# A change to a kernel

A Trainium2 kernel in raw Bass. Each change is traced through the code before it is run; then its result is given, and at the end why.

## The inputs

From the reference program:

~~~python
D_MODEL = 1024
BATCH = 1
SEQ = 512
DEPTH = 2
MEM_LEN = 256
EPS = 1e-6
ROPE_THETA = 500000.0
Q_BLOCK = 128
DIFF_HEADS = 8
DIFF_HEAD_DIM = 64
DIFF_V_DIM = 2 * DIFF_HEAD_DIM
DIFF_ROT_DIM = DIFF_HEAD_DIM // 4
DIFF_QK_WIDTH = DIFF_HEADS * 2 * DIFF_HEAD_DIM
DIFF_V_WIDTH = DIFF_HEADS * DIFF_V_DIM
DIFF_LAMBDA_STD = 0.1
MLA_HEADS = 8
MLA_Q_LORA = 512
MLA_KV_LORA = 256
MLA_NOPE_DIM = 64
MLA_ROPE_DIM = 32
MLA_V_DIM = 64
MLA_QK_DIM = MLA_NOPE_DIM + MLA_ROPE_DIM
MLA_V_WIDTH = MLA_HEADS * MLA_V_DIM
CROSS_HEADS = 4
CROSS_HEAD_DIM = 128
CROSS_WIDTH = CROSS_HEADS * CROSS_HEAD_DIM
N_BRANCHES = 3
FFN_HIDDEN = -(-8 * D_MODEL // (3 * 256)) * 256
IN_SIZES = (DIFF_QK_WIDTH, DIFF_QK_WIDTH, DIFF_V_WIDTH, MLA_Q_LORA, MLA_KV_LORA, MLA_ROPE_DIM, CROSS_WIDTH, N_BRANCHES * D_MODEL)
IN_COLS = sum(IN_SIZES)
IN_SPLIT_POINTS = tuple(sum(IN_SIZES[:j + 1]) for j in range(len(IN_SIZES) - 1))
kernel_name = "hybrid_diffattn_mla_memxattn_gated_trunk"
def setup_inputs(seed: int = 0) -> dict:
    key = jax.random.key(seed)
    ks = iter(jax.random.split(key, 32))
    def w(shape):
        return jax.random.normal(next(ks), shape, jnp.float32) * (shape[-2] ** -0.5)
    def gain(shape):
        return 1.0 + 0.02 * jax.random.normal(next(ks), shape, jnp.float32)
    x = jax.random.normal(next(ks), (BATCH, SEQ, D_MODEL), jnp.float32)
    mem = jax.random.normal(next(ks), (BATCH, MEM_LEN, D_MODEL), jnp.float32)
    offsets = jax.random.randint(next(ks), (BATCH, 1), 0, 1024, dtype=jnp.int32)
    positions = offsets + jnp.arange(SEQ, dtype=jnp.int32)[None, :]
    return {
        "x": x,
        "mem": mem,
        "positions": positions,
        "attn_norm_w": gain((DEPTH, D_MODEL)),
        "w_in": w((DEPTH, D_MODEL, IN_COLS)),
        "diff_lambda": DIFF_LAMBDA_STD * jax.random.normal(next(ks), (DEPTH, 4, DIFF_HEAD_DIM), jnp.float32),
        "diff_subln_w": gain((DEPTH, DIFF_V_DIM)),
        "w_o_diff": w((DEPTH, DIFF_V_WIDTH, D_MODEL)),
        "mla_q_norm_w": gain((DEPTH, MLA_Q_LORA)),
        "mla_w_uq": w((DEPTH, MLA_Q_LORA, MLA_HEADS * MLA_QK_DIM)),
        "mla_kv_norm_w": gain((DEPTH, MLA_KV_LORA)),
        "mla_w_ukv": w((DEPTH, MLA_KV_LORA, MLA_HEADS * (MLA_NOPE_DIM + MLA_V_DIM))),
        "w_o_mla": w((DEPTH, MLA_V_WIDTH, D_MODEL)),
        "mem_norm_w": gain((DEPTH, D_MODEL)),
        "w_mem_kv": w((DEPTH, D_MODEL, 2 * CROSS_WIDTH)),
        "w_o_cross": w((DEPTH, CROSS_WIDTH, D_MODEL)),
        "w_out": w((DEPTH, D_MODEL, D_MODEL)),
        "ffn_norm_w": gain((DEPTH, D_MODEL)),
        "w_gate_up": w((DEPTH, D_MODEL, 2 * FFN_HIDDEN)),
        "w_down": w((DEPTH, FFN_HIDDEN, D_MODEL)),
        "final_norm_w": gain((D_MODEL,)),
    }
def setup_inputs(seed=0):
    import zlib
    import numpy as np
    out = dict(_drawn_inputs(seed))
    spreads = {}
    factors = {'attn_norm_w': 2.793,
     'diff_subln_w': 4.478,
     'mla_q_norm_w': 8.0,
     'mla_kv_norm_w': 8.0,
     'mem_norm_w': 8.0,
     'ffn_norm_w': 2.901,
     'final_norm_w': 2.949}
    for name, (base, spread) in spreads.items():
        noise = np.random.default_rng([zlib.crc32(name.encode()), seed]).standard_normal(out[name].shape)
        drawn = base * np.exp(spread * noise) if base else spread * noise
        out[name] = __import__('jax').numpy.asarray(drawn.astype(out[name].dtype))
    for name, factor in factors.items():
        out[name] = (out[name] * factor).astype(out[name].dtype)
    return out
~~~

## The kernel

This version passes the check below. Parts that the changes do not touch are left out, as marked.

~~~python
import math
from contextlib import ExitStack
import numpy as np
import concourse.bass as bass
from concourse import mybir
F32 = mybir.dt.float32
F32R = mybir.dt.float32r
BF16 = mybir.dt.bfloat16
I32 = mybir.dt.int32
ACT = mybir.ActivationFunctionType
ALU = mybir.AluOpType
AX = mybir.AxisListType
P = 128
D = 1024
SEQ = 512
MEM = 256
# ... lines 17 to 19 left out
KD = D // P
NT = SEQ // P
NM = MEM // P
HEADS = 8
CROSS = 4
ROT_D, ROT_M = 16, 32
Q_LORA, KV_LORA = 512, 256
QT, KVT = Q_LORA // P, KV_LORA // P
# ... lines 28 to 33 stand in the diff
C_DQ, C_DK, C_DV, C_CQ, C_CKV, C_KR, C_XQ, C_GATE = 0, 1024, 2048, 3072, 3584, 3840, 3872, 4384
MASKED = -3.0e38
# ... lines 36 to 39 left out
GATES_N, GATES_A, GATES_Z, GATES_B, GATES_L = 0, 1, 4, 5, 19
NOPE, ROPE_M, V_M = 64, 32, 64
CAUSAL = NT * (NT + 1) // 2 * P
G_ATTN, G_FFN, G_MEM, G_Q, G_KV, G_SUB, G_LAM, G_N = 0, 8, 16, 24, 28, 30, 31, 32
# ... lines 44 to 47 left out
class Tally:
    def __init__(self, sem, by, before=1, **stages):
        self.sem, self.by, self.start, total = sem, by, {}, 0
        for name, (per, steps) in stages.items():
            self.start[name] = (total, per)
            total += per * steps
        self.total, self.before = total, before
    def at(self, layer, stage, step=0, k=0):
        base, per = self.start[stage]
        return layer * self.total + step * per + (self.before + base + k)
    def index(self, layer, stage, step=0, k=0):
        base, per = self.start[stage]
        return layer * self.total + step * per + (base + k)
    def end(self, layers):
# ... lines 62 to 68 stand in the diff
            return ctx.enter_context(nc.semaphore(name))
        def bank(name):
            return ctx.enter_context(nc.psum_tensor(name, [P, 512], F32))
        cursor = [(nc.sbuf_base + 2047) // 2048 * 2048]
        def here(name, shape, dt=F32):
            t = nc.alloc_sbuf_tensor_at(name, shape, dt, offset=cursor[0])
            size = int(np.prod(shape[1:])) * (2 if dt == BF16 else 4)
            cursor[0] += (size + 31) // 32 * 32
            return t
# ... lines 78 to 86 left out
        h_hi = here("h_hi", [P, KD, SEQ], F32R)
        h_lo = here("h_lo", [P, KD, SEQ], F32R)
        raw = [here(f"raw{s}", [P, KD * P]) for s in range(2)]
        w_hi = [here(f"w_hi{s}", [P, KD * P], F32R) for s in range(4)]
        w_lo = [here(f"w_lo{s}", [P, KD * P], F32R) for s in range(4)]
        tables_d = here("tables_d", [P, 2, SEQ])
        cos_d, sin_d = tables_d[:, 0, :], tables_d[:, 1, :]
        cos_m, sin_m = (here(n, [P, SEQ]) for n in ("cos_m", "sin_m"))
        x_sum_at = cursor[0]
        x_sum = here("x_sum", [P, SEQ])
        rstd_x = nc.alloc_sbuf_tensor_at("rstd_x", [P, SEQ], F32, offset=x_sum_at)
# ... lines 98 to 104 left out
        ident = here("ident", [P, P])
        ident_b = here("ident_b", [P, P], BF16)
        mask_b = here("mask_b", [P, 2, P], BF16)
        ones = here("ones", [P, P])
        ones_r = here("ones_r", [P, P], F32R)
        gains = here("gains", [P, P])
        gl = here("gl", [P, G_N])
# ... lines 112 to 117 stand in the diff
        assert cursor[0] <= nc.sbuf_usable_end, (cursor[0], nc.sbuf_usable_end)
        def at(name, offset, shape, dt=F32):
            return nc.alloc_sbuf_tensor_at(name, shape, dt, offset=base + offset)
        KB = 1024
        outs = at("outs", 0, [P, 16, SEQ])
        outs_lo = at("outs_lo", 0, [P, 16, SEQ], F32R)
# ... lines 124 to 131 stand in the diff
        cq_hi = at("cq_hi", 32 * KB, [P, QT, SEQ], F32R)
        cq_lo = at("cq_lo", 40 * KB, [P, QT, SEQ], F32R)
        ckv_hi = at("ckv_hi", 48 * KB, [P, KVT, SEQ], F32R)
        ckv_lo = at("ckv_lo", 52 * KB, [P, KVT, SEQ], F32R)
        T = 56 * KB
# ... lines 137 to 146 left out
        mkT = at("mkT", T + 34 * KB, [P, SEQ])
# ... lines 148 to 187 left out
        y_out = nc.alloc_sbuf_tensor_at("y_out", [P, NT, D], F32, offset=h_at)
        proj = [bank("proj0"), bank("proj1")]
        score = [bank("score0"), bank("score1"), bank("score2")]
        flip = [bank("flip0"), bank("flip1")]
        att = bank("att")
# ... lines 193 to 198 stand in the diff
        assert sum(per * steps for per, steps in SLOTS.values()) % 4 == 0
        slot_lo = Tally(sem("slot_lo"), "pool", 2, **SLOTS)
        slot_done = Tally(sem("slot_done"), "pe", **SLOTS)
# ... lines 202 to 212 left out
        exp_done = Tally(sem("exp_done"), "act", C=(4, CROSS), B=(12, HEADS))
        prob_ready = Tally(sem("prob_ready"), "ve", C=(1, CROSS), B=(2, HEADS))
        FLIPS = dict(C=(4, CROSS), B=(7, HEADS))
        flip_full = Tally(sem("flip_full"), "pe", **FLIPS)
        flip_hi = Tally(sem("flip_hi"), "act", **FLIPS)
        flip_read = Tally(sem("flip_read"), "ve", **FLIPS)
        ATT = dict(C=(1, CROSS), B=(2, HEADS))
        att_full = Tally(sem("att_full"), "pe", **ATT)
        att_read = Tally(sem("att_read"), "ve", **ATT)
        kv_copied = Tally(sem("kv_copied"), "act", C=(2, CROSS))
        xq_copied = Tally(sem("xq_copied"), "ve", C=(1, CROSS))
        v_copied = Tally(sem("v_copied"), "ve", B=(1, HEADS))
        GATE = dict(N=(1, 1), A=(3, 1), Z=(1, 1), B=(2, HEADS - 1), L=(5, 1))
        gate_copied = Tally(sem("gate_copied"), "act", **GATE)
        gate_stored = [Tally(sem(f"gate_stored{b}"), "act", A=((32, 16)[b], 1), Z=((0, 16)[b], 1), B=(16, HEADS - 1), L=((48, 32)[b], 1)) for b in range(2)]
# ... lines 228 to 240 stand in the diff
        SQ = dict(C=(1, CROSS), F=(4, 2), H=(2, 4))
# ... lines 242 to 253 stand in the diff
        mem_loaded = Tally(sem("mem_loaded"), "act", H=(32, 1))
        memh_hi = Tally(sem("memh_hi"), "act", N1=(KD, 1))
        memh_lo = Tally(sem("memh_lo"), "ve", N1=(KD, 1))
# ... lines 257 to 277 left out
        pre_vec, mem_stored, tables_stored, mem_scaled, rope_ready = (sem(n) for n in ("pre_vec", "mem_stored", "tables_stored", "mem_scaled", "rope_ready"))
        x_moved, x_squared, mem_copied = (sem(n) for n in ("x_moved", "x_squared", "mem_copied"))
# ... lines 280 to 293 stand in the diff
        ]
        def ring(stage, s, e=0):
            first, per = slot_done.start[stage]
            return (first + e * per + s) % 4
        def of_head(n, k):
            return ("Z", 0, (8, 0, 7)[k]) if n == 0 else ("B", n - 1, (0, 1, 3)[k])
        V, Q, K = range(3)
# ... lines 301 to 317 left out
        def _(sp):
# ... lines 319 to 322 left out
            def slot(l, stage, step, s, *parts):
                sp.wait_ge(slot_lo.sem, slot_lo.at(l, stage, step, s - 1))
                assert len(parts) == 2
                half = ring(stage, s, step if stage == "B" else 0) % 2
                for col, src in parts:
                    n, width = src.shape[1], src.shape[2]
                    sp.dma_start(raw[half][:, col:col + n * width].rearrange("p (k n) -> p k n", k=n),
                                 src).then_inc(raw_full[half], 16)
            def tiles(w, l, k0, k1, col, width=P):
                v = w.rearrange("l (k p) n -> l p k n", p=P)
                v = v[l:l + 1] if isinstance(l, int) else v[bass.ds(l, 1)]
                v = v[:, :, k0:k1, bass.ds(col, width)]
                return v.rearrange("a p k n -> (a p) k n")
            def whole(w, l, col):
                return (0, tiles(w, l, 0, 4, col)), (4 * P, tiles(w, l, 4, 8, col))
# ... lines 338 to 346 left out
            def gate(l, i):
                return whole(w_in, l, C_GATE + i * P)
            for l in range(DEPTH):
# ... lines 350 to 355 left out
                slot(l, "N", 0, 1, *gate(l, GATES_N))
                if l == 0:
                    sp.dma_start(mem_in[:, :, :], mem[0, :, :].rearrange("(t p) d -> p t d", p=P)).then_inc(in_mem, 16)
                slot(l, "N", 0, 2, *whole(w_in, l, C_CQ))
                slot(l, "N", 0, 3, *whole(w_mem_kv, l, 0))
# ... lines 361 to 372 stand in the diff
                slot(l, "Z", 0, 3, *two_tiles(l, 2 * P))
                slot(l, "Z", 0, 4, *gate(l, GATES_Z))
                slot(l, "Z", 0, 5, *wide(l, 0))
                slot(l, "Z", 0, 6, *wide(l, HEADS * NOPE))
                slot(l, "Z", 0, 7, *whole(w_in, l, C_DK))
# ... lines 378 to 402 left out
                            slot(l, "H", jj, 4 * e + c, (0, tiles(w_down, l, k, k + 3, jj * (2 * P) + e * P)),
                                 (3 * P, tiles(w_down, l, k + 3, k + n, jj * (2 * P) + e * P)))
# ... lines 405 to 410 left out
        def _(pool):
# ... lines 412 to 444 left out
            def low(s):
                for c in range(0, KD * P, 2 * P):
                    cols = slice(c, c + 2 * P)
                    ins = g.tensor_tensor(w_lo[s][:, cols], raw[s % 2][:, cols], w_hi[s][:, cols].bitcast(F32), ALU.subtract)
# ... lines 449 to 454 left out
        def _(pe):
# ... lines 456 to 483 left out
            def sum_squares(l, stage, k, *tiles):
                pe.wait_ge(ssq_read.sem, ssq_read.at(l, stage, 0, k))
                for n, t in enumerate(tiles):
                    ins = mm(ssq[:, :], ones[:, :], t, start=n == 0, stop=n == len(tiles) - 1)
                ins.then_inc(ssq_full.sem, 1)
            def flip_bank(l, stage, step, k):
                pe.wait_ge(flip_read.sem, flip_read.at(l, stage, step, k - 1) if stage == "B" or k else flip_read.at(l, stage, step, 0))
                return flip_of(step, k) if stage == "B" else flip[k % 2]
            def causal_scores(l, h, n):
                pe.wait_ge(exp_done.sem, exp_done.at(l, "B", h, 4 * n))
# ... lines 494 to 509 left out
                    pe.wait_ge(prob_ready.sem, prob_ready.at(l, "B", h, n + 1))
# ... lines 511 to 520 left out
                pe.wait_ge(flip_read.sem, flip_read.at(l, "B", h, 7))
                pe.wait_ge(att_read.sem, att_read.at(l, "B", h, 1))
# ... lines 523 to 525 left out
                pe.wait_ge(flip_read.sem, flip_read.at(l, "B", h, 4))
                pe.wait_ge(att_read.sem, att_read.at(l, "B", h))
# ... lines 528 to 533 left out
                pe.wait_ge(v_copied.sem, v_copied.at(l, "B", h, 1))
# ... lines 535 to 540 left out
            def query_tiles(l, s, banks, frees):
                for n in range(2):
                    unit(l, "Z", 0, s, banks[n], frees[n], QT, cq_rhs, first=n * QT * P).then_inc((tile_done, slot_done)[n].sem, 1)
            def key_tiles(l, s, banks):
                w = ring("Z", s)
                pe.wait_ge(slot_lo.sem, slot_lo.at(l, "Z", 0, s + 1))
                pe.wait_ge(pair_lo.sem, pair_lo.at(l, "A", 0, QT + KVT))
                for n, b in enumerate(banks):
                    pe.wait_ge(uq_copied.sem, uq_copied.at(l, "Z", 0, n + 1))
# ... lines 550 to 555 stand in the diff
                for t, b in enumerate(banks):
                    pe.wait_ge(k_nope_copied.sem, k_nope_copied.at(l, "Z", 0, t + 1))
                    c = slice(t * P, (t + 1) * P)
                    product([(b[:, :], ckv_hi[:, k, c], ckv_lo[:, k, c], w_hi[w][:, 512 * k:512 * k + 512], w_lo[w][:, 512 * k:512 * k + 512])
                             for k in range(KVT)]).then_inc((tile_done if t < 3 else slot_done).sem, 1)
            def head_squares(l, h):
                pe.wait_ge(a_split.sem, a_split.at(l, "B", h, 1))
# ... lines 563 to 565 left out
                pe.wait_ge(mla_ready.sem, mla_ready.at(l, "B", h, 1))
                pe.wait_ge(mq_copied.sem, mq_copied.at(l, "B", h, 1))
                causal_scores(l, h, 0)
            def head(l, h):
# ... lines 570 to 572 left out
                unit(l, "B", h, 0, 0, (gate_copied, gate_copied.at(l, "B", h)) if h else (diff_ready, diff_ready.at(l, "B", 0, 2)),
                     KD, h_rhs, w=w(0)).then_inc(slot_done.sem, 1)
                if h:
                    pe.wait_ge(diff_ready.sem, diff_ready.at(l, "B", h, 2))
                    head_squares(l, h - 1)
                pe.wait_ge(qk_split.sem, qk_split.at(l, "B", h, 2))
                causal_scores(l, h, 1)
                causal_flip(l, h, 0, 0)
                unit(l, "B", h, 1, 1, (ssq_read, ssq_read.at(l, "B", h)) if h else (v_copied, v_copied.at(l, "B", 0, 1)),
                     KD, h_rhs, w=w(1)).then_inc(slot_done.sem, 1)
                causal_flip(l, h, 0, 1)
                causal_scores(l, h, 2)
                unit(l, "B", h, 2, 0, (v_copied, v_copied.at(l, "B", n, 1)), KD, h_rhs, w=w(2)).then_inc(slot_done.sem, 1)
                latent_attend(l, h)
                unit(l, "B", h, 3, 1, (diff_ready, diff_ready.at(l, "B", n, 1)), KD, h_rhs, w=w(3)).then_inc(slot_done.sem, 1)
# ... lines 588 to 590 left out
                unit(l, "B", h, 4, 0, None, 4, lambda k: h_rhs(k + 4), first=4 * P, start=False, w=w(4)).then_inc(slot_done.sem, 1)
# ... lines 592 to 595 left out
                def gate(i, b, free):
                    unit(l, "L", 0, i, b, free, KD, h_rhs).then_inc(slot_done.sem, 1)
                gate(0, 0, (gate_copied, gate_copied.at(l, "L")))
                pe.wait_ge(diff_ready.sem, diff_ready.at(l, "B", h, 2))
                head_squares(l, h - 1)
                pe.wait_ge(qk_split.sem, qk_split.at(l, "B", h, 2))
# ... lines 602 to 612 left out
                unit(l, "L", 0, 4, 0, None, 4, lambda k: h_rhs(k + 4), first=4 * P, start=False).then_inc(slot_done.sem, 1)
                causal_attend(l, h)
                pe.wait_ge(a_squared.sem, a_squared.at(l, "L", 0, 1))
                pe.wait_ge(gate_copied.sem, gate_copied.at(l, "L", 0, 4))
                pe.wait_ge(exp_done.sem, exp_done.at(l, "B", h + 1))
# ... lines 618 to 635 left out
                pe.wait_ge(kv_copied.sem, kv_copied.at(l, "C", i, 2))
                pe.wait_ge(xq_copied.sem, xq_copied.at(l, "C", i, 1))
                pe.wait_ge(exp_done.sem, exp_done.at(l, "C", i))
# ... lines 639 to 643 left out
                pe.wait_ge(prob_ready.sem, prob_ready.at(l, "C", i, 1))
# ... lines 645 to 650 left out
                pe.wait_ge(flip_read.sem, flip_read.at(l, "C", i, 4))
                pe.wait_ge(att_read.sem, att_read.at(l, "C", i))
# ... lines 653 to 655 left out
                pe.wait_ge(kv_copied.sem, kv_copied.at(l, "C", i, 2))
# ... lines 657 to 660 left out
                unit(l, "C", i, 0, 0, (kv_copied, kv_copied.at(l, "C", i + 1)), KD, h_rhs).then_inc(slot_done.sem, 1)
# ... lines 662 to 664 left out
                unit(l, "C", i, 3, 1, (kv_copied, kv_copied.at(l, "C", i + 1, 1)), KD, h_rhs).then_inc(slot_done.sem, 1)
# ... lines 666 to 684 left out
                     before=lambda k: pe.wait_ge(pair_lo.sem, pair_lo.at(l, "A", 0, k + 1 - KD))).then_inc(slot_done.sem, 1)
# ... lines 686 to 689 left out
                    pe.wait_ge(sq_added.sem, sq_added.at(l, "C"))
                    sum_squares(l, "N1", 0, x_sum[:, :])
                unit(l, "N", 0, 1, score[1], (oc_used, oc_used.at(l, "E")), KD, h_rhs).then_inc(slot_done.sem, 1)
# ... lines 693 to 700 left out
                unit(l, "N", 0, 2, 1, (tile_ready, tile_ready.at(l, "C")), KD, h_rhs).then_inc(slot_done.sem, 1)
                if l == 0:
                    pe.wait_ge(sq_added.sem, sq_added.at(l, "C"))
                    sum_squares(l, "N1", 0, x_sum[:, :])
                    pe.wait_ge(mem_copied, KD // 2)
                pe.wait_ge(memh_lo.sem, memh_lo.at(l, "N1", 0, KD))
                project_mem(l, "N", 0, 3, att, (att_read, att_read.at(l, "C")))
                project_mem(l, "N", 0, 4, score[0], (exp_done, exp_done.at(l, "C")))
                pe.wait_ge(gate_copied.sem, gate_copied.at(l, "N", 0, 1))
                flip_memory(l, 0)
            for l in range(DEPTH):
# ... lines 712 to 715 left out
                    project_mem(l, "C", i, 1, 1, (tile_ready, tile_ready.at(l, "C", i + 1)))
# ... lines 717 to 723 left out
                unit(l, "A", 0, 0, 0, (kv_copied, kv_copied.at(l, "C", CROSS)), KD, h_rhs).then_inc(slot_done.sem, 1)
                if l == 0:
                    pe.wait_ge(rope_ready, 1)
                    pe.wait_ge(flip_read.sem, flip_read.at(l, "C", i, 2))
                    flip_rope((0, 1))
                unit(l, "A", 0, 1, 1, (tile_ready, tile_ready.at(l, "C", CROSS)), KD, h_rhs).then_inc(slot_done.sem, 1)
                if l == 0:
                    flip_rope((2, 3))
                pe.wait_ge(sq_added.sem, sq_added.at(l, "F"))
                sum_squares(l, "A", 0, q_sum[:, :])
# ... lines 734 to 758 stand in the diff
                    head(l, h)
                last_head(l, HEADS - 1)
# ... lines 761 to 779 left out
                                pe.wait_ge(ssq_read.sem, ssq_read.at(l, "B", HEADS))
                                pe.wait_ge(gate_copied.sem, gate_copied.at(l, "L", 0, 5))
                            if e == 0:
                                pe.wait_ge(mix_split.sem, mix_split.at(l, "E", 0, k + 1))
                        unit(l, "F", jj, e, e % 2, (tile_ready, tile_ready.at(l, "F", jj, e - 1)), KD,
                             lambda k: (mix_hi[:, k, :], mix_lo[:, k, :]), before=mixed).then_inc(slot_done.sem, 1)
                unit(l, "G", 0, 0, 0, (tile_ready, tile_ready.at(l, "F", 1, 3)), KD, h_rhs,
                     before=lambda k: pe.wait_ge(pair_lo.sem, pair_lo.at(l, "F", 0, k + 1))).then_inc(slot_done.sem, 1)
                pe.wait_ge(sq_added.sem, sq_added.at(l, "H"))
# ... lines 789 to 802 left out
                    unit(l, "H", jj, 4 * e + c, e, (tile_ready, tile_ready.at(l, "H", jj, e - 1)) if c == 0 else None, n,
                         lambda q: (hid_hi[:, k + q, :], hid_lo[:, k + q, :]), start=c == 0, stop=c == 3).then_inc(slot_done.sem, 1)
# ... lines 805 to 829 left out
        def _(act):
# ... lines 831 to 841 left out
            def split_ahead(l, stage, step, s, e=0):
                n = slot_hi.index(l, stage, step, s)
                act.wait_ge(slot_done.sem, slot_done.at(l, stage, step, s))
                q = s + AHEAD
                w = ring(stage, q, e)
                act.wait_ge(raw_full[w % 2], n * 16 + (AHEAD * 16 + (16 if w % 2 else 32)))
                copy(w_hi[w][:, :], raw[w % 2][:, :]).then_inc(slot_hi.sem, 1)
            def copy_gate(l, stage, step, s, b, k):
                t = gate_stored[k % 2]
                act.wait_ge(slot_done.sem, slot_done.at(l, stage, step, s + 1))
                act.wait_ge(t.sem, t.at(l, stage, step, 16 * (k // 2)))
                copy(gate_out[k % 2][:, :], proj[b][:, :]).then_inc(gate_copied.sem, 1)
            def store_gate(l, stage, step, k, i, first=0):
                act.wait_ge(gate_copied.sem, gate_copied.at(l, stage, step, k - first + 1))
                act.dma_start(gate_scratch[bass.ds(i, 1), :, :].rearrange("a p n -> (a p) n"), gate_out[k % 2][:, :]).then_inc(gate_stored[k % 2].sem, 16)
# ... lines 857 to 877 left out
                    act.wait_ge(att_full.sem, att_full.at(l, "B", h, n))
# ... lines 879 to 883 left out
                act.wait_ge(att_full.sem, att_full.at(l, "B", h))
# ... lines 885 to 887 left out
                    act.wait_ge(tile_done.sem, tile_done.at(l, "Z", 0, s))
                else:
                    act.wait_ge(slot_done.sem, slot_done.at(l, "Z", 0, s + 1))
# ... lines 891 to 893 left out
                    act.wait_ge(tile_done.sem, tile_done.at(l, "Z", 0, k + 4))
# ... lines 895 to 911 left out
            def rms(l, stage, step, k, sums=ssq, r=rstd):
                act.wait_ge(ssq_full.sem, ssq_full.at(l, stage, step, k + 1))
                sc.activation(r[:, :], sums[:, :], ACT.Ln, bias=eps[:, 0:1]).then_inc(ssq_read.sem, 1)
                act.wait_ge(ssq_read.sem, ssq_read.at(l, stage, step, k + 1))
                sc.activation(r[:, :], r[:, :], ACT.Exp, scale=-0.5).then_inc(rms_ready.sem, 1)
            def pair_high(l, stage, k, dst, step=0):
                act.wait_ge(pair_ready.sem, pair_ready.at(l, stage, step, k + 1))
                copy(dst, pair[:, k % 2, :]).then_inc(pair_hi.sem, 1)
# ... lines 920 to 1061 left out
            def new_layer(l):
# ... lines 1063 to 1080 left out
                act.dma_start(gate_scratch[GATES_N, :, :], gate_n_raw[:, :]).then_inc(gate_n_stored.sem, 16)
                if l == 0:
                    for f, b in enumerate(mem_bank):
                        act.wait_ge(memh_lo.sem, memh_lo.at(l, "N1", 0, 2 * f + 2))
                        copy(mem_n[:, 2 * f:2 * f + 2, :].rearrange("p k n -> p (k n)"), b[:, :]).then_inc(mem_copied, 1)
                    act.wait_ge(mem_copied, KD // 2)
                    act.dma_start(mem_scratch[:, :, :], mem_n[:, :, :]).then_inc(mem_stored, 16)
# ... lines 1088 to 1093 stand in the diff
                out_cross(l, "N", 0, 4, score[0], vT[:, 0:MEM], MEM)
                split_ahead(l, "N", 0, 4)
                memory_high(l, 0)
            for l in range(DEPTH):
# ... lines 1098 to 1109 left out
                i = CROSS - 1
                cross_step(l, i)
                split_ahead(l, "A", 0, 0)
                if l == 0:
# ... lines 1114 to 1146 stand in the diff
                query_nope(l, 2, 3, 0, att)
                query_nope(l, 3, 3, 1, proj[1])
                split_ahead(l, "Z", 0, 4)
                copy_gate(l, "Z", 0, 4, 0, 1)
# ... lines 1151 to 1250 left out
        def _(ve):
# ... lines 1252 to 1258 left out
            def chain(ins):
                state["n"] += 1
                ins.then_inc(vec_step.sem, 1)
                ve.wait_ge(vec_step.sem, state["origin"] + state["n"])
# ... lines 1263 to 1266 left out
            def rope(dst, src, rows, cos, sin, mask, last):
                ve.wait_ge(last[0].sem, last[1])
                v.tensor_tensor(mid[rows, :], src[rows, :], cos[rows, :], ALU.mult)
                chain(v.stream_shuffle(rot[rows, :], src[rows, :], mask))
                chain(v.tensor_tensor(rot[rows, :], rot[rows, :], sin[rows, :], ALU.mult))
                return v.tensor_tensor(dst[rows, :], mid[rows, :], rot[rows, :], ALU.add)
            def query_low(l, h):
                for k, (q, hi, lo) in enumerate(((q1, slice(0, 64), slice(64, P)), (q2, slice(64, P), slice(0, 64)))):
                    ve.wait_ge(qk_hi.sem, qk_hi.at(l, "B", h, k + 1))
                    ins = v.tensor_tensor(q[lo, :], mid[hi, :], q[hi, :].bitcast(F32), ALU.subtract)
# ... lines 1277 to 1317 left out
            def query_rope(l, r, b):
                if r == 0:
                    ve.wait_ge(tile_done.sem, tile_done.at(l, "Z", 0, 1))
                else:
                    ve.wait_ge(slot_done.sem, slot_done.at(l, "Z", 0, 2))
                    ve.wait_ge(mla_ready.sem, mla_ready.at(l, "Z", 0, 1))
                dst = gate_in[:, 4 + r, :]
                v.tensor_tensor(dst, b[:, :], cos_m[:, :], ALU.mult)
                chain(v.stream_shuffle(rot[:, :], b[:, :], SHUF_M))
                chain(v.tensor_tensor(rot[:, :], rot[:, :], sin_m[:, :], ALU.mult))
                v.tensor_tensor(dst, dst, rot[:, :], ALU.add).then_inc(mla_ready.sem, 1)
# ... lines 1329 to 1340 left out
            def out_qk(l, h, which, b, last=None):
                stage, step, s = of_head(h, which)
                ve.wait_ge(slot_done.sem, slot_done.at(l, stage, step, s + 1))
                last = last or (qk_split, qk_split.at(l, "B", h, 1 if which == K else 0))
                rope(mid, b, slice(0, P), cos_d, sin_d, SHUF_D, last).then_inc(diff_ready.sem, 1)
            def rms(l, stage, k):
                ve.wait_ge(rms_ready.sem, rms_ready.at(l, stage, 0, k + 1))
            def newton(r, cols=SEQ):
                w = square[:, 0:cols]
                chain(v.tensor_tensor(w, r[:, 0:cols], r[:, 0:cols], ALU.mult))
                chain(v.scalar_tensor_tensor(w, ssq[:, 0:cols], EPS, w, ALU.add, ALU.mult))
                chain(v.tensor_scalar(w, w, -0.5, 1.5, ALU.mult, ALU.add))
                return v.tensor_tensor(r[:, 0:cols], r[:, 0:cols], w, ALU.mult)
            def norm(l, stage, k0, src, gain, n, hi, lo):
                def low(k):
                    ve.wait_ge(pair_hi.sem, pair_hi.at(l, stage, 0, k0 + k + 1))
                    v.tensor_tensor(lo[:, k, :], pair[:, (k0 + k) % 2, :], hi[:, k, :].bitcast(F32), ALU.subtract).then_inc(pair_lo.sem, 1)
                for k in range(n):
                    if k >= 2:
                        ve.wait_ge(pair_lo.sem, pair_lo.at(l, stage, 0, k0 + k - 1))
                    v.scalar_tensor_tensor(pair[:, (k0 + k) % 2, :], src[:, k, :], gl[:, gain + k:gain + k + 1], rstd[:, :],
                                           ALU.mult, ALU.mult).then_inc(pair_ready.sem, 1)
                    if k:
                        low(k - 1)
                low(n - 1)
# ... lines 1366 to 1544 left out
            def new_layer(l):
                begin(l, "N1")
                v.tensor_copy(gl[:, :], gains[:, l * G_N:(l + 1) * G_N]).then_inc(gl_ready.sem, 1)
                ve.wait_ge(gl_ready.sem, gl_ready.at(l, "N1", 0, 1))
                if l:
                    for k in range(KD):
                        ve.wait_ge(memh_hi.sem, memh_hi.at(l, "N1", 0, k + 1))
# ... lines 1552 to 1558 stand in the diff
                out_cq(l, 0, "N", 0, 2)
                if l == 0:
                    rope_rows()
                memory_low(l, 0)
            for l in range(DEPTH):
# ... lines 1564 to 1573 left out
                i = CROSS - 1
                begin(l, "C", i)
# ... lines 1576 to 1599 stand in the diff
                else:
                    ve.wait_ge(mem_loaded.sem, mem_loaded.at(l, "H"))
# ... lines 1602 to 1617 stand in the diff
                values_low(l, 0)
                end("P")
                for h in range(HEADS - 1):
                    head(l, h)
                last_head(l, HEADS - 1)
# ... lines 1623 to 1699 left out
def kernel(**inputs):
# ... lines 1701 to 1706 left out
    arrays, args = {}, []
    for name in names:
# ... lines 1709 to 1717 left out
        args.append(nc.dram_tensor(f"in_{name}", a.shape, mybir.dt.from_np(a.dtype), kind="ExternalInput").ap())
    args.append(nc.dram_tensor("out", (1, SEQ, D), F32, kind="ExternalOutput").ap())
    args.append(nc.dram_tensor("mem_scratch", (P, KD, MEM), F32, kind="Internal").ap())
# ... lines 1721 to 1726 stand in the diff
~~~

## The check

Each version is built for the chip and then run in the instruction-level simulator with its race detector on. The run must end, and the outputs must be finite and agree with the reference within bounds. A version can fail by a data race, a semaphore race, a deadlock, NaN or inf, wrong values, a read of memory that it has not written, or a refusal by the build. The simulator fills memory that was never written with NaN and refuses most reads of bytes that still belong to an earlier tile. The race detector takes semaphore waits and drains, with what follows from them, as order. Queue order serves between TensorE's matmuls and transposes, except in the row-tile case below; on another engine it does not order a compute instruction's write after an earlier compute instruction's read, whatever the distance. It also counts as data races, when nothing orders them, two engines on one PSUM bank and 32-partition quadrant, reads included; two matmuls from different row tiles of one tiling mode into one bank and quadrant; and two Pool instructions in which different Q7 cores both read or both write the same 16 partitions, the cores being counted from each operand's start partition. A wait on an engine's compute instruction covers its earlier compute instructions. Most reads of SBUF or PSUM bytes last written under another tensor's name are refused, padding included.

## Change 1, to the kernel above

~~~diff
--- before.py
+++ after.py
@@ -28,6 +28,7 @@
 FFN = 2816
 FT = FFN // P
 DOWN = (6, 6, 5, 5)
+KV_ROWS = ((0, 3), (3, 3), (6, 2))
 DIFF_SCALE = 64 ** -0.5
 MLA_SCALE = 96 ** -0.5
 CROSS_SCALE = 128 ** -0.5
@@ -62,7 +63,7 @@
         return self.before + layers * self.total
 def build_trunk(nc, x, mem, positions, attn_norm_w, w_in, diff_lambda, diff_subln_w, w_o_diff,
                 mla_q_norm_w, mla_w_uq, mla_kv_norm_w, mla_w_ukv, w_o_mla, mem_norm_w, w_mem_kv,
-                w_o_cross, w_out, ffn_norm_w, w_gate_up, w_down, final_norm_w, out, mem_scratch, table_scratch, x_scratch, gate_scratch):
+                w_o_cross, w_out, ffn_norm_w, w_gate_up, w_down, final_norm_w, out, mem_scratch, table_scratch, x_scratch, gate_scratch, rstd_scratch):
     ctx = ExitStack()
     with ctx:
         def sem(name):
@@ -112,6 +113,7 @@
         stat = {k: [here(f"{n}_{k}", [P, NT]) for n in ("top", "bias", "total", "inv")]
                 for k in ("m", "d1", "d2")}
         lam_scale = here("lam_scale", [P, NT])
+        rstd_n, rstd_n2, kv_mean, kv_scale = (here(n, [P, NT]) for n in ("rstd_n", "rstd_n2", "kv_mean", "kv_scale"))
         warm = here("warm", [P, 1])
         eps = here("eps", [P, 1])
         pool_mark = here("pool_mark", [P, 4])
@@ -124,8 +126,8 @@
         mv = at("mv", 0, [P, HEADS, NT, P], F32R)
         mem_hi = at("mem_hi", 0, [P, KD, MEM], F32R)
         mem_lo = at("mem_lo", 8 * KB, [P, KD, MEM], F32R)
-        ckv_raw = at("ckv_raw", 0, [P, KVT, SEQ])
-        ckv_sq = at("ckv_sq", 4 * KB, [P, KVT, SEQ])
+        kv_nat = at("kv_nat", 0, [P, NT, KV_LORA + ROPE_M])
+        kv_square = at("kv_square", 6 * KB, [P, NT, KV_LORA])
         cq_raw = at("cq_raw", 16 * KB, [P, QT, SEQ])
         q_sum = nc.alloc_sbuf_tensor_at("q_sum", [P, SEQ], F32, offset=rstd_at)
         mem_n = at("mem_n", 88 * KB, [P, KD, MEM])
@@ -193,6 +195,7 @@
         ssq = score[2]
         x_bank = [flip[0], flip[1], att, score[0], score[1], proj[1]]
         mem_bank = [flip[0], flip[1], att, score[0]]
+        kv_bank = [score[0], score[1], flip[0], flip[1]]
         raw_full = [sem("raw_full0"), sem("raw_full1")]
         SLOTS = dict(N=(5, 1), C=(4, CROSS - 1), A=(6, 1), Z=(9, 1), B=(5, HEADS - 1), L=(5, 1), E=(8, 2), F=(4, 2), G=(4, FT // 2), H=(8, 4))
         slot_hi = Tally(sem("slot_hi"), "act", **SLOTS)
@@ -228,13 +231,13 @@
         gate_n_stored = Tally(sem("gate_n_stored"), "act", N=(16, 1))
         gate_loaded = [Tally(sem(f"gate_loaded{b}"), "act", E=(96, 2)) for b in range(2)]
         gate_scaled = Tally(sem("gate_scaled"), "ve", E=(12, 2))
-        mla_ready = Tally(sem("mla_ready"), "ve", A=(1, 1), Z=(2, 1), B=(1, HEADS))
+        mla_ready = Tally(sem("mla_ready"), "ve", Z=(3, 1), B=(1, HEADS))
         diff_ready = Tally(sem("diff_ready"), "ve", B=(2, HEADS))
         qk_hi = Tally(sem("qk_hi"), "act", B=(6, HEADS))
         qk_split = Tally(sem("qk_split"), "ve", B=(2, HEADS))
         x_stored = Tally(sem("x_stored"), "act", N1=(16, 1))
         x_loaded = Tally(sem("x_loaded"), "act", E=(16, 1))
-        SSQ = dict(N1=(1, 1), A=(2, 1), B=(1, HEADS), N2=(1, 1))
+        SSQ = dict(N1=(1, 1), A=(1, 1), B=(1, HEADS), N2=(1, 1))
         ssq_full = Tally(sem("ssq_full"), "pe", **SSQ)
         ssq_read = Tally(sem("ssq_read"), "act", **SSQ)
         rms_ready = Tally(sem("rms_ready"), "act", **SSQ)
@@ -242,12 +245,19 @@
         tile_ready = Tally(sem("tile_ready"), "ve", **SQ)
         sq_done = Tally(sem("sq_done"), "act", **SQ)
         sq_added = Tally(sem("sq_added"), "ve", 2, **SQ)
-        ckv_copied = Tally(sem("ckv_copied"), "ve", A=(2, 1))
-        ckv_squared = Tally(sem("ckv_squared"), "act", A=(2, 1))
+        rstd_done = Tally(sem("rstd_done"), "ve", N1=(1, 1))
+        rstd_stored = Tally(sem("rstd_stored"), "act", N=(16, 1))
+        rstd_loaded = Tally(sem("rstd_loaded"), "act", A=(16, 1))
+        kv_done = Tally(sem("kv_done"), "pe", A=(3, 1))
+        kv_squared = Tally(sem("kv_squared"), "act", A=(4, 1))
+        kv_meaned = Tally(sem("kv_meaned"), "ve", A=(1, 1))
+        kv_rooted = Tally(sem("kv_rooted"), "act", A=(2, 1))
+        kv_ready = Tally(sem("kv_ready"), "ve", Z=(NT, 1))
+        kv_flipped = Tally(sem("kv_flipped"), "pe", Z=(3, 1))
         a_squared = Tally(sem("a_squared"), "act", B=(2, HEADS - 1), L=(1, 1))
         a_split = Tally(sem("a_split"), "ve", B=(1, HEADS - 1))
         NORM = dict(A=(QT + KVT, 1), F=(4, 2), H=(2, 4))
-        pair_ready = Tally(sem("pair_ready"), "ve", **NORM)
+        pair_ready = Tally(sem("pair_ready"), "ve", A=(QT, 1), F=(4, 2), H=(2, 4))
         pair_hi = Tally(sem("pair_hi"), "act", KD + 1, **NORM)
         pair_lo = Tally(sem("pair_lo"), "ve", KD + 1, **NORM)
         gl_ready = Tally(sem("gl_ready"), "ve", N1=(1, 1))
@@ -280,14 +290,14 @@
         rope_flipped, rope_read = sem("rope_flipped"), sem("rope_read")
         y_ready, y_flipped, y_copied, y_rstd, stored = (sem(n) for n in ("y_ready", "y_flipped", "y_copied", "y_rstd", "stored"))
         y_scaled = [sem("y_scaled0"), sem("y_scaled1")]
-        vec_step = Tally(sem("vec_step"), "ve", N1=(5, 1), C=(2, CROSS), A=(3, 1), P=(10, 1), B=(12, HEADS - 1), L=(7, 1),
+        vec_step = Tally(sem("vec_step"), "ve", N1=(4, 1), C=(2, CROSS), A=(1, 1), P=(13, 1), B=(12, HEADS - 1), L=(7, 1),
                          E=(4, 2), N2=(4, 1), G=(2, FT // 2))
         tallies = [
             sq_done, sq_added, slot_hi, slot_done, tile_done, uq_copied, k_nope_copied, mv_high, mv_split, mq_copied, low_copied, om_done, score_full, bias_ready,
             exp_done, prob_ready, flip_full, flip_hi, flip_read, att_full, att_read, kv_copied,
             mla_ready, diff_ready, qk_hi, qk_split, x_stored, x_loaded, mem_loaded, xq_copied, v_copied, gate_copied, *gate_stored, gate_n_stored,
-            *gate_loaded, gate_scaled, ssq_full, ssq_read, rms_ready, tile_ready, ckv_copied,
-            ckv_squared, a_squared, a_split, pair_ready, pair_hi, pair_lo, gl_ready, memh_hi, memh_lo,
+            *gate_loaded, gate_scaled, ssq_full, ssq_read, rms_ready, tile_ready, rstd_done, rstd_stored, rstd_loaded, kv_done,
+            kv_squared, kv_meaned, kv_rooted, kv_ready, kv_flipped, a_squared, a_split, pair_ready, pair_hi, pair_lo, gl_ready, memh_hi, memh_lo,
             outs_split_hi, outs_split, sig_ready, od_used, om_used, oc_used, mix_ready,
             mix_split_hi, mix_split, gate_read, silu_sig, gate_used, hid_ready, hid_split_hi, hid_split,
             vec_step,
@@ -361,12 +371,11 @@
                 slot(l, "N", 0, 4, *whole(w_mem_kv, l, 512))
                 with sp.Fori(0, CROSS - 1) as i:
                     cross_slots(l, i)
-                slot(l, "A", 0, 0, *whole(w_in, l, C_CKV))
-                slot(l, "A", 0, 1, *gate(l, GATES_A))
-                slot(l, "A", 0, 2, *whole(w_in, l, C_CKV + P))
-                slot(l, "A", 0, 3, *gate(l, GATES_A + 1))
-                slot(l, "A", 0, 4, (0, tiles(w_in, l, 0, 4, C_KR - 64, 96)), (4 * 96, tiles(w_in, l, 4, 8, C_KR - 64, 96)))
-                slot(l, "A", 0, 5, *gate(l, GATES_A + 2))
+                for i in range(3):
+                    slot(l, "A", 0, i, *gate(l, GATES_A + i))
+                for s, (k, n) in enumerate(KV_ROWS):
+                    slot(l, "A", 0, 3 + s, (0, tiles(w_in, l, k, k + n - 1, C_CKV, KV_LORA + ROPE_M)),
+                         ((n - 1) * (KV_LORA + ROPE_M), tiles(w_in, l, k + n - 1, k + n, C_CKV, KV_LORA + ROPE_M)))
                 slot(l, "Z", 0, 0, *whole(w_in, l, C_DQ))
                 slot(l, "Z", 0, 1, *two_tiles(l, HEADS * NOPE))
                 slot(l, "Z", 0, 2, *two_tiles(l, 0))
@@ -550,6 +559,30 @@
                     c = [slice(512 * k + n * P, 512 * k + (n + 1) * P) for k in range(KVT)]
                     product([(b[:, :], w_hi[w][:, c[k]], w_lo[w][:, c[k]], ckv_hi[:, k, :], ckv_lo[:, k, :])
                              for k in range(KVT)]).then_inc((tile_done if n < 3 else slot_done).sem, 1)
+            def latent_keys(l, banks):
+                width = KV_LORA + ROPE_M
+                pe.wait_ge(exp_done.sem, exp_done.at(l, "B", 0))
+                pe.wait_ge(flip_read.sem, flip_read.at(l, "B", 0))
+                for s, (k0, n) in enumerate(KV_ROWS):
+                    w = ring("A", 3 + s)
+                    pe.wait_ge(slot_lo.sem, slot_lo.at(l, "A", 0, 4 + s))
+                    for t, b in enumerate(banks):
+                        c = slice(t * P, (t + 1) * P)
+                        for k in range(n):
+                            o, m, first = b[:, 0:width], slice(k * width, (k + 1) * width), k0 + k == 0
+                            mm(o, h_hi[:, k0 + k, c], w_hi[w][:, m], start=first, stop=False)
+                            mm(o, h_lo[:, k0 + k, c], w_hi[w][:, m], start=False, stop=False)
+                            ins = mm(o, h_hi[:, k0 + k, c], w_lo[w][:, m], start=False, stop=k0 + k == KD - 1)
+                        if s == 2 and t < 3:
+                            ins.then_inc(kv_done.sem, 1)
+                    ins.then_inc(slot_done.sem, 1)
+            def flip_keys(l):
+                pe.wait_ge(kv_ready.sem, kv_ready.at(l, "Z", 0, NT))
+                pe.wait_ge(ssq_read.sem, ssq_read.at(l, "A", 0, 1))
+                for n, (b, c0, c1) in enumerate(((score[1], 0, P), (score[2], P, 2 * P), (score[0], 2 * P - NOPE, 2 * P + ROPE_M))):
+                    for t in range(NT):
+                        ins = nc.tensor.transpose(b[0:c1 - c0, t * P:(t + 1) * P], kv_nat[:, t, c0:c1], ident[:, :])
+                    ins.then_inc(kv_flipped.sem, 1)
             def value_tiles(l, s, banks):
                 w = ring("Z", s)
                 pe.wait_ge(slot_lo.sem, slot_lo.at(l, "Z", 0, s + 1))
@@ -734,25 +767,23 @@
                 if l == 0:
                     pe.wait_ge(rope_read, 4)
                 cross_flip(l, i)
-                unit(l, "A", 0, 2, 0, (ckv_copied, ckv_copied.at(l, "A", 0, 1)), KD, h_rhs).then_inc(slot_done.sem, 1)
+                unit(l, "A", 0, 2, 0, (gate_copied, gate_copied.at(l, "A", 0, 1)), KD, h_rhs).then_inc(slot_done.sem, 1)
                 cross_attend(l, i)
-                unit(l, "A", 0, 3, 1, (gate_copied, gate_copied.at(l, "A", 0, 1)), KD, h_rhs).then_inc(slot_done.sem, 1)
-                unit(l, "A", 0, 4, 0, (ckv_copied, ckv_copied.at(l, "A", 0, 2)), KD, h_rhs, width=96).then_inc(slot_done.sem, 1)
-                unit(l, "A", 0, 5, 1, (gate_copied, gate_copied.at(l, "A", 0, 2)), KD, h_rhs).then_inc(slot_done.sem, 1)
-                pe.wait_ge(ckv_squared.sem, ckv_squared.at(l, "A", 0, 2))
-                sum_squares(l, "A", 1, ckv_sq[:, 0, :], ckv_sq[:, 1, :])
-                unit(l, "Z", 0, 0, score[0], (exp_done, exp_done.at(l, "B", 0)), KD, h_rhs).then_inc(slot_done.sem, 1)
+                latent_keys(l, kv_bank)
+                unit(l, "Z", 0, 0, 1, (gate_copied, gate_copied.at(l, "A", 0, 2)), KD, h_rhs).then_inc(slot_done.sem, 1)
                 pe.wait_ge(pair_lo.sem, pair_lo.at(l, "A", 0, QT))
-                query_tiles(l, 1, (score[1], proj[0]), (None, (mla_ready, mla_ready.at(l, "A", 0, 1))))
-                query_tiles(l, 2, (flip[0], flip[1]), ((flip_read, flip_read.at(l, "B", 0)), None))
-                query_tiles(l, 3, (att, proj[1]), ((att_read, att_read.at(l, "B", 0)), (gate_copied, gate_copied.at(l, "A", 0, 3))))
-                unit(l, "Z", 0, 4, 0, (mla_ready, mla_ready.at(l, "Z", 0, 2)), KD, h_rhs).then_inc(slot_done.sem, 1)
+                query_tiles(l, 1, (proj[0], att), ((gate_copied, gate_copied.at(l, "A", 0, 3)), (att_read, att_read.at(l, "B", 0))))
+                flip_keys(l)
+                query_tiles(l, 2, (flip[0], flip[1]), (None, None))
+                query_tiles(l, 3, (att, proj[1]), ((mla_ready, mla_ready.at(l, "Z", 0, 2)), (diff_ready, diff_ready.at(l, "B", 0, 1))))
+                unit(l, "Z", 0, 4, 0, (mla_ready, mla_ready.at(l, "Z", 0, 1)), KD, h_rhs).then_inc(slot_done.sem, 1)
                 key_tiles(l, 5, (flip[0], flip[1], att, proj[1]))
                 value_tiles(l, 6, (flip[0], flip[1], att, proj[1]))
                 unit(l, "Z", 0, 7, 0, (gate_copied, gate_copied.at(l, "Z", 0, 1)), KD, h_rhs).then_inc(slot_done.sem, 1)
                 unit(l, "Z", 0, 8, 1, (mv_split, mv_split.at(l, "Z", 0, 4)), KD, h_rhs).then_inc(slot_done.sem, 1)
                 pe.wait_ge(ssq_read.sem, ssq_read.at(l, "B", 0))
-                pe.wait_ge(diff_ready.sem, diff_ready.at(l, "B", 0, 1))
+                pe.wait_ge(pair_lo.sem, pair_lo.at(l, "A", 0, QT + KVT))
+                pe.wait_ge(mla_ready.sem, mla_ready.at(l, "Z", 0, 3))
                 latent_scores(l, 0)
                 flip_values(l, 0)
                 for h in range(HEADS - 1):
@@ -1088,6 +1119,8 @@
                 rms(l, "N1", 0, 0, r=rstd_x)
                 split_ahead(l, "N", 0, 2)
                 split_ahead(l, "N", 0, 3)
+                act.wait_ge(rstd_done.sem, rstd_done.at(l, "N1", 0, 1))
+                act.dma_start(rstd_scratch[:, :], rstd_x[0:1, :]).then_inc(rstd_stored.sem, 16)
                 squares(l, "C", 0, 0, cq_raw[:, 0, :])
                 out_cross(l, "N", 0, 3, att, kT[:, 0:MEM], MEM)
                 act.wait_ge(mem_stored, 16)
@@ -1114,33 +1147,41 @@
                     act.wait_ge(rope_read, 2)
                     act.dma_start(table_scratch[:, :, :], tables_d[:, :, :]).then_inc(tables_stored, 16)
                 act.wait_ge(x_stored.sem, x_stored.at(l, "N1", 0, 16))
-                def ckv_square(j):
-                    act.wait_ge(ckv_copied.sem, ckv_copied.at(l, "A", 0, j + 1))
-                    sc.activation(ckv_sq[:, j, :], ckv_raw[:, j, :], ACT.Square, scale=float(KV_LORA) ** -0.5).then_inc(ckv_squared.sem, 1)
-                ckv_square(0)
+                copy_gate(l, "A", 0, 0, 0, 0)
                 split_ahead(l, "A", 0, 1)
-                copy_gate(l, "A", 0, 1, 1, 0)
+                store_gate(l, "A", 0, 0, GATES_A)
+                act.wait_ge(rstd_stored.sem, rstd_stored.at(l, "N", 0, 16))
+                act.dma_start(rstd_n[:, :], rstd_scratch[0, :].rearrange("(t p) -> p t", p=P), allow_slow_non_contiguous=True).then_inc(rstd_loaded.sem, 16)
+                copy_gate(l, "A", 0, 1, 1, 1)
                 split_ahead(l, "A", 0, 2)
-                store_gate(l, "A", 0, 0, GATES_A)
+                store_gate(l, "A", 0, 1, GATES_A + 1)
                 cross_high(l, i)
                 rms(l, "A", 0, 0)
-                split_ahead(l, "A", 0, 3)
                 for k in range(QT):
                     pair_high(l, "A", k, cq_hi[:, k, :])
-                ckv_square(1)
-                copy_gate(l, "A", 0, 3, 1, 1)
+                copy_gate(l, "A", 0, 2, 0, 2)
+                split_ahead(l, "A", 0, 3)
+                store_gate(l, "A", 0, 2, GATES_A + 2)
                 split_ahead(l, "A", 0, 4)
-                store_gate(l, "A", 0, 1, GATES_A + 1)
                 split_ahead(l, "A", 0, 5)
-                copy_gate(l, "A", 0, 5, 1, 2)
-                rms(l, "A", 0, 1)
+                for t, b in enumerate(kv_bank):
+                    if t < 3:
+                        act.wait_ge(kv_done.sem, kv_done.at(l, "A", 0, t + 1))
+                    else:
+                        act.wait_ge(slot_done.sem, slot_done.at(l, "A", 0, 6))
+                    sc.activation(kv_square[:, t, :], b[:, 0:KV_LORA], ACT.Square, scale=float(KV_LORA) ** -0.5,
+                                  accum_out=kv_mean[:, t:t + 1]).then_inc(kv_squared.sem, 1)
                 split_ahead(l, "Z", 0, 0)
-                store_gate(l, "A", 0, 2, GATES_A + 2)
-                for k in range(KVT):
-                    pair_high(l, "A", QT + k, ckv_hi[:, k, :])
+                act.wait_ge(kv_meaned.sem, kv_meaned.at(l, "A", 0, 1))
+                sc.activation(kv_scale[:, :], kv_mean[:, :], ACT.Ln, bias=eps[:, 0:1]).then_inc(kv_rooted.sem, 1)
+                act.wait_ge(kv_rooted.sem, kv_rooted.at(l, "A", 0, 1))
+                sc.activation(kv_scale[:, :], kv_scale[:, :], ACT.Exp, scale=-0.5).then_inc(kv_rooted.sem, 1)
                 split_ahead(l, "Z", 0, 1)
                 query_high(l, 0)
                 split_ahead(l, "Z", 0, 2)
+                for k in range(KVT):
+                    act.wait_ge(kv_flipped.sem, kv_flipped.at(l, "Z", 0, k + 1))
+                    sc.activation(ckv_hi[:, k, :], score[1 + k][:, :], ACT.Copy, scale=gl[:, G_KV + k:G_KV + k + 1]).then_inc(pair_hi.sem, 1)
                 query_nope(l, 0, 2, 0, flip[0])
                 query_nope(l, 1, 2, 1, flip[1])
                 split_ahead(l, "Z", 0, 3)
@@ -1552,7 +1593,8 @@
                         v.scalar_tensor_tensor(mem_lo[:, k, :], mem_n[:, k, :], gl[:, G_MEM + k:G_MEM + k + 1],
                                                mem_hi[:, k, :].bitcast(F32), ALU.mult, ALU.subtract).then_inc(memh_lo.sem, 1)
                 rms(l, "N1", 0)
-                chain(newton(rstd_x))
+                newton(rstd_x).then_inc(rstd_done.sem, 1)
+                ve.wait_ge(rstd_done.sem, rstd_done.at(l, "N1", 0, 1))
                 chain(v.memset(q_sum[:, :], 0.0))
                 end("N1")
                 out_xq(l, "N", 0)
@@ -1576,24 +1618,16 @@
                 cross_prob(l, i)
                 end("C")
                 begin(l, "A")
-                def out_ckv(j):
-                    ve.wait_ge(slot_done.sem, slot_done.at(l, "A", 0, 2 * j + 1))
-                    v.tensor_tensor(ckv_raw[:, j, :], proj[0][:, :], rstd_x[:, :], ALU.mult).then_inc(ckv_copied.sem, 1)
-                out_ckv(0)
                 if l == 0:
                     rope_tables()
                 cross_low(l, i)
                 rms(l, "A", 0)
-                out_ckv(1)
                 norm(l, "A", 0, cq_raw, G_Q, QT, cq_hi, cq_lo)
                 cross_out(l, i)
-                ve.wait_ge(slot_done.sem, slot_done.at(l, "A", 0, 5))
-                chain(rope(mkT, proj[0], slice(64, 96), cos_m, sin_m, SHUF_M, (pair_lo, pair_lo.at(l, "A", 0, QT))))
-                v.tensor_tensor(mkT[64:96, :], mkT[64:96, :], rstd_x[64:96, :], ALU.mult).then_inc(mla_ready.sem, 1)
-                ve.wait_ge(mla_ready.sem, mla_ready.at(l, "A", 0, 1))
-                rms(l, "A", 1)
-                ve.wait_ge(ckv_squared.sem, ckv_squared.at(l, "A", 0, 2))
-                norm(l, "A", QT, ckv_raw, G_KV, KVT, ckv_hi, ckv_lo)
+                ve.wait_ge(rstd_loaded.sem, rstd_loaded.at(l, "A", 0, 16))
+                chain(v.tensor_tensor(rstd_n2[:, :], rstd_n[:, :], rstd_n[:, :], ALU.mult))
+                ve.wait_ge(kv_squared.sem, kv_squared.at(l, "A", 0, 4))
+                v.tensor_tensor(kv_mean[:, :], kv_mean[:, :], rstd_n2[:, :], ALU.mult).then_inc(kv_meaned.sem, 1)
                 end("A")
                 if l == 0:
                     ve.wait_ge(tables_stored, 16)
@@ -1602,16 +1636,29 @@
                 begin(l, "P")
                 v.tensor_tensor(cos_d, cos_d, rstd_x[:, :], ALU.mult)
                 chain(v.tensor_tensor(sin_d, sin_d, rstd_x[:, :], ALU.mult))
-                out_qk(l, 0, Q, score[0], (pair_lo, pair_lo.at(l, "A", 0, QT + KVT)))
+                ve.wait_ge(kv_rooted.sem, kv_rooted.at(l, "A", 0, 2))
+                chain(v.tensor_tensor(kv_scale[:, :], kv_scale[:, :], rstd_n[:, :], ALU.mult))
+                for t, b in enumerate(kv_bank):
+                    v.tensor_scalar(kv_nat[:, t, 0:KV_LORA], b[:, 0:KV_LORA], kv_scale[:, t:t + 1], None, ALU.mult)
+                    v.tensor_scalar(kv_nat[:, t, KV_LORA:KV_LORA + ROPE_M], b[:, KV_LORA:KV_LORA + ROPE_M],
+                                    rstd_n[:, t:t + 1], None, ALU.mult).then_inc(kv_ready.sem, 1)
+                out_qk(l, 0, Q, proj[1], (pair_lo, pair_lo.at(l, "A", 0, QT)))
                 query_low(l, 0)
-                query_rope(l, 0, score[1])
-                query_rope(l, 1, proj[0])
+                query_rope(l, 0, proj[0])
+                query_rope(l, 1, att)
+                for k in range(KVT):
+                    ve.wait_ge(pair_hi.sem, pair_hi.at(l, "A", 0, QT + k + 1))
+                    v.scalar_tensor_tensor(ckv_lo[:, k, :], score[1 + k][:, :], gl[:, G_KV + k:G_KV + k + 1], ckv_hi[:, k, :].bitcast(F32),
+                                           ALU.mult, ALU.subtract).then_inc(pair_lo.sem, 1)
+                ve.wait_ge(kv_flipped.sem, kv_flipped.at(l, "Z", 0, 3))
+                ve.wait_ge(mla_ready.sem, mla_ready.at(l, "Z", 0, 2))
+                rope(mkT, score[0], slice(64, 96), cos_m, sin_m, SHUF_M, (qk_split, qk_split.at(l, "B", 0, 1))).then_inc(mla_ready.sem, 1)
                 v.memset(k1_lo[64:P, :].bitcast(F32), 0.0)
                 v.memset(k2_lo[0:64, :].bitcast(F32), 0.0)
                 latent_rows(l, 0)
                 for t, b in enumerate((flip[0], flip[1], att, proj[1])):
                     latent_value_low(l, t, b)
-                out_qk(l, 0, K, proj[0])
+                out_qk(l, 0, K, proj[0], (mla_ready, mla_ready.at(l, "Z", 0, 3)))
                 key_low(l, 0)
                 out_v(l, 0, 1)
                 maxima(l, "B", 0, 0, "m", MLA_SCALE)
@@ -1721,6 +1768,7 @@
     args.append(nc.dram_tensor("table_scratch", (P, 2, SEQ), F32, kind="Internal").ap())
     args.append(nc.dram_tensor("x_scratch", (P, KD, SEQ), F32, kind="Internal").ap())
     args.append(nc.dram_tensor("gate_scratch", (GATES, P, SEQ), F32, kind="Internal").ap())
+    args.append(nc.dram_tensor("rstd_scratch", (1, SEQ), F32, kind="Internal").ap())
     build_trunk(nc, *args)
     r = run_bass_kernel_spmd(nc, [arrays], core_ids=[0])
     return r.results[0]["out"]
~~~

### Trace

1. The hunks, in order.
- `KV_ROWS` is new, `rstd_scratch` is a new DRAM tensor, and four [P, NT] SBUF tensors are added.
- `ckv_raw`/`ckv_sq` become `kv_nat` (0 to 4.5 KiB) and `kv_square` (6 to 10 KiB). `kv_bank` names score[0], score[1], flip[0], flip[1].
- Tallies: `mla_ready` loses A and has Z=3. SSQ has A=1, `pair_ready` has A=QT, and nine tallies replace two. `vec_step` has N1=4, A=1, P=13.
- SP: A slots 0 to 2 carry gates, 3 to 5 carry 288-column rows.
- PE: `latent_keys` and `flip_keys` are added, and bank assignments in A and Z change.
- ACT: rstd is stored and reloaded, squares use `accum_out`, and `ckv_hi` comes from the flipped banks.
- VE: scales, `kv_nat`, `ckv_lo` and `mkT` move into P.

2. Weight slots. Parts are `tiles(w_in, l, k, k + n - 1, ...)` and one tile at column (n-1)*288. For n=3 that fills 576 + 288 = 864 of 1024 columns, and for n=2 it fills 576. `low(s)` still processes all 1024 columns; the tail holds older data of `raw`, same name. Columns 3584 to 3872 are CKV plus KR. Two parts per slot keep `raw_full` at 32 per slot. PE consumes A0, A1, A2, A3 to A5, Z0, the SP order, and each `latent_keys` pass increments `slot_done` once: six in A.

3. `latent_keys`. The wait `slot_lo.at(l, "A", 0, 4 + s)` is slot 3+s plus one. For s=0, k=0 `start` is true in each of four separate banks. In the middle pass k0+k is 3 to 5 with no start, and at s=2 the stop falls at 7. Each bank has one open group, so no `first_mm` clears another group's bits, which the Trainium skill's PSUM page warns of. The product hi·hi + lo·hi + hi·lo puts tokens on partitions.

4. Are the four banks free then? `exp_done.at(l, "B", 0)` freed score[0] and score[1] for Z writes before, and `flip_read.at(l, "B", 0)` freed both flips. For l=0 `rope_read` 4 is waited earlier on PE. The banks are free.

5. ACT squares. Bank t<3 waits `kv_done` t+1, bank 3 waits `slot_done` A 6. PE is then on another bank. `kv_square` lies over `mem_hi`/`mem_lo`, whose `project_mem` reads precede `kv_done` on PE. `mv` overwrites these bytes only after value tiles, behind kv_squared, kv_ready and PE. The scale 1/16 under Square with the accumulator gives the mean of 256.

6. The rstd path. `newton(rstd_x).then_inc(rstd_done.sem, 1)` precedes the ACT store; the reload waits `rstd_stored` 16, and VE waits `rstd_loaded` 16. The pattern `(t p) -> p t` gives rstd_n[p, t] for token t*128+p, matching slice c in `latent_keys`. Every row of `rstd_x` is equal, since the sums come from a `ones` matmul, so row 0 suffices. Could the store see a later write? ACT waits `rstd_stored` in A, long before the next write of `x_sum`. Does ACT stall at `rstd_done`? The next ACT line, `squares(l, "C", ...)`, already depended on VE past `newton`.

7. Scales. kv_mean times rstd² arrives through `kv_meaned`; Ln, own wait, Exp, then `kv_rooted` 2 to VE. `kv_scale` times `rstd_n` is chained before use. The KR columns get rstd_n alone. Gains come in after the flip through `gl[:, G_KV + k...]`. Arithmetic equals the old one.

8. Chain counts. N1: newton has three inside, plus the memset: 4. A: the old three were the mkT rope; now one for rstd_n2. P: 10 plus kv_scale plus two in the mkT rope: 13. All agree.

9. `flip_keys`. `kv_ready` NT follows VE's reads of all four banks, and each increment sits on the second of a pair of writes. score[2] is freed by `ssq_read.at(l, "A", 0, 1)`; `newton`'s earlier read precedes VE's `sq_added` F. The third block takes columns 192 to 288, so KR lands on rows 64 to 95, where `rope(mkT, score[0], slice(64, 96), ...)` reads it. Input, identity and output are all fp32.

10. Does `query_tiles(l, 2, (flip[0], flip[1]), (None, None))` race? VE's reads of both flips are before kv_ready NT, already waited on PE, and ACT's squares precede those. Closed.

11. The remaining banks. A2 in proj[0] waits gate copy 1, Z0 in proj[1] waits copy 2, Z1 in proj[0] waits copy 3, and att waits `att_read`. Then att waits `mla_ready` Z 2, proj[1] waits `diff_ready` B 0 1, and Z4 in proj[0] waits `mla_ready` Z 1. Each names the VE instruction that finished that bank.

12. `ckv_hi`/`ckv_lo`. ACT reads score[1+k] after `kv_flipped` k+1; VE reads it after `pair_hi` QT+k+1, while ACT is on the other bank. Before `latent_scores`, PE waits `pair_lo` QT+KVT and `mla_ready` Z 3, which cover score[1], score[2] and score[0].

13. VE scratch `mid` and `rot`. Query 0 uses `pair_lo` QT, and the kv_scale chain additionally covers everything before it on VE. The mkT rope waits `mla_ready` 2 for rot and qk_split 1; the K rope waits `mla_ready` 3. Removed `out_ckv` waits served its own bank; whether `rope_tables` leaned on one stands in lines left out.

14. Cycles. ACT's `split_ahead` Z 1 needs only Z0, and Z 2 needs the first query pair, which PE issues before `flip_keys`. `kv_ready` needs `kv_rooted`, issued after split Z 0, which needs A done. VE reaches `query_rope` after `query_low`, fed by `query_high` before split Z 2. Key slot 5 comes from split Z 2 if AHEAD is 3; its value is left out, but the split order is unchanged. No cycle appears.

15. Legality. `accum_out` and a [P,1] scale on Copy agree with the Trainium skill's ScalarE page: pointer scale and accumulator work for any table. `allow_slow_non_contiguous` is a builder argument whose acceptance is not printed. SBUF grows by 128 bytes; the total cannot be formed.

16. Weighing: no fault followed to a failure. The riskiest access is PE's rewrite of flip[0]/flip[1] and score[1] after VE and ACT reads, closed by `pe.wait_ge(kv_ready.sem, kv_ready.at(l, "Z", 0, NT))`. The forecast is a pass, with the unprinted layout and helper waits as residual risk.

Verdict before the run: it passes the check (chance of passing: 80 in 100).

### Result

The version passed the check. It also gave the right result on a Trainium2 chip.

## Why change 1 passed

A near version failed with a data race:

~~~text
RaceCondition: Single-core race (core 0)
WRITE(mid_136) without proper synchronization with prior op READ(mid_136) which is DVE instruction #200, but this WRITE is only synchronized with DVE instructions through #199.
Prior Instruction I-12242 : DVE TensorTensor wait:S[vec_step]>=24 out=[dt.float32@mkT_129_set+32768:[[512, 32], [1, 512]]] in=[dt.float32@mid_136_set+32768:[[512, 32], [1, 512]], dt.float32@rot_135_set+32768:[[512, 32], [1, 512]]] op=AluOpType.add  update:S[mla_ready]++1
[cut]
~~~

From that version to this one:

~~~diff
--- before.py
+++ after.py
@@ -1659,5 +1659,5 @@
                 for t, b in enumerate((flip[0], flip[1], att, proj[1])):
                     latent_value_low(l, t, b)
-                out_qk(l, 0, K, proj[0])
+                out_qk(l, 0, K, proj[0], (mla_ready, mla_ready.at(l, "Z", 0, 3)))
                 key_low(l, 0)
                 out_v(l, 0, 1)
~~~

The weak point is the scratch `mid`. The new `rope(mkT, score[0], slice(64, 96), ...)` ends in an unchained add that reads `mid` and only increments `mla_ready`. The next rope, in `out_qk(l, 0, K, proj[0], ...)`, begins by overwriting `mid`. The passing line hands that rope `(mla_ready, mla_ready.at(l, "Z", 0, 3))`, the count which that add completes.

Without the argument, `out_qk` falls back to `qk_split` 1, raised by `query_low` before the mkT rope. Its other wait, `slot_done` for Z slot 7, comes from work PE issues before its own `mv_split` Z 4 and `mla_ready` Z 3 waits, and no earlier wait of PE carries the add, so it does not cover the add.

The message names the read: I-12242, a 32-row add into `mkT`, DVE #200, ordered only through #199. Its `vec_step` 24 fits the mkT rope's second chain: 1 + 4 + 8 + 1 + 10, given a start value of 1. The writer's id is cut; it is likely the K rope's first multiply.

The deciding rule is the checker's: queue order on VE does not order a write after an earlier read. The kernel before the change kept this safe with `chain(rope(mkT, ...))` and a wait on `mla_ready` A 1. The passing version also ran correctly on a chip; the near version on a chip is not run.

The trace in hindsight. Step 13 decided it: "the K rope waits `mla_ready` 3" is exactly the order that the near version lacked, though the step did not say why `qk_split` 1 falls short, and step 16 ranked the flip and score banks as riskier.

Step 11 is false in "Each names the VE instruction that finished that bank": the three `gate_copied` waits name ACT copies, since `copy(...).then_inc(gate_copied.sem, 1)` stands in the ACT code. The waits still free the banks.

Steps 13 (`rope_tables`), 14 (AHEAD) and 15 (`allow_slow_non_contiguous`, the SBUF total) rested on unprinted lines. The pass settles these doubts for the build and the check.

To carry over. When a rope through shared VE scratch is moved and loses its trailing chain or wait, check that the next writer of that scratch is ordered, by a wait or an explicit drain, behind the moved rope's last read, not only behind an older instruction.
